# A change to a kernel

A Trainium2 kernel in raw Bass. Each change is traced through the code before it is run; then its result is given, and at the end why.

## The inputs

From the reference program:

~~~python
D_MODEL = 1024
BATCH = 1
SEQ = 512
DEPTH = 2
CHUNK = 64
N_MIXERS = 4
Q_BLOCK = 128
EPS = 1e-6
NEG_INF = -1e30
CONV_WIDTH = 3
MLA_HEADS = 16
MLA_Q_LORA = 256
MLA_KV_LORA = 256
MLA_NOPE = 64
MLA_ROPE = 32
MLA_V = 64
ROPE_THETA = 10000.0
GMLP_BLOCK = 128
GMLP_HALF = 2 * D_MODEL
GMLP_GROUPS = 8
GMLP_GC = GMLP_HALF // GMLP_GROUPS
SWA_WINDOW = 128
WIN_CHUNKS = SWA_WINDOW // CHUNK
WIN_KEYS = WIN_CHUNKS * CHUNK
SWA_Q_HEADS = 16
SWA_KV_HEADS = 4
SWA_GROUP = SWA_Q_HEADS // SWA_KV_HEADS
SWA_HD = 64
REL_BUCKETS = 32
REL_MAX_DIST = 128
FFN_HIDDEN = ((8 * D_MODEL + 3 * 256 - 1) // (3 * 256)) * 256
kernel_name = "hybrid_chunk_causal_interleaved_trunk"
_drawn_inputs = setup_inputs
def setup_inputs(seed: int = 0) -> dict:
    key = jax.random.key(seed)
    ks = iter(jax.random.split(key, 40))
    f32 = jnp.float32
    def w(shape, fan_in):
        return jax.random.normal(next(ks), shape, f32) * fan_in ** -0.5
    def gain(shape):
        return 1.0 + 0.05 * jax.random.normal(next(ks), shape, f32)
    na, nb, ncm, nd = (n_layers_of(m) for m in range(N_MIXERS))
    d = D_MODEL
    return {
        "x": jax.random.normal(next(ks), (BATCH, SEQ, d), f32),
        "norm_mix_g": gain((DEPTH, d)),
        "norm_ffn_g": gain((DEPTH, d)),
        "ffn_w_gate": w((DEPTH, d, FFN_HIDDEN), d),
        "ffn_w_up": w((DEPTH, d, FFN_HIDDEN), d),
        "ffn_w_down": w((DEPTH, FFN_HIDDEN, d), FFN_HIDDEN),
        "final_norm_g": gain((d,)),
        "rel_bias": 0.5 * jax.random.normal(next(ks), (REL_BUCKETS, SWA_Q_HEADS), f32),
        "conv_w_in": w((na, d, 3 * d), d),
        "conv_w": w((na, CONV_WIDTH, d), CONV_WIDTH),
        "conv_w_out": w((na, d, d), d),
        "mla_w_dq": w((nb, d, MLA_Q_LORA), d),
        "mla_q_norm_g": gain((nb, MLA_Q_LORA)),
        "mla_w_uq": w((nb, MLA_Q_LORA, MLA_HEADS * (MLA_NOPE + MLA_ROPE)), MLA_Q_LORA),
        "mla_w_dkv": w((nb, d, MLA_KV_LORA + MLA_ROPE), d),
        "mla_kv_norm_g": gain((nb, MLA_KV_LORA)),
        "mla_w_ukv": w((nb, MLA_KV_LORA, MLA_HEADS * (MLA_NOPE + MLA_V)), MLA_KV_LORA),
        "mla_w_o": w((nb, MLA_HEADS * MLA_V, d), MLA_HEADS * MLA_V),
        "gmlp_w_in": w((ncm, d, 2 * GMLP_HALF), d),
        "gmlp_ln_g": gain((ncm, GMLP_HALF)),
        "gmlp_ln_b": 0.02 * jax.random.normal(next(ks), (ncm, GMLP_HALF), f32),
        "gmlp_w_s": w((ncm, GMLP_GROUPS, GMLP_BLOCK, GMLP_BLOCK), GMLP_BLOCK),
        "gmlp_b_s": gain((ncm, GMLP_GROUPS, GMLP_BLOCK)),
        "gmlp_w_out": w((ncm, GMLP_HALF, d), GMLP_HALF),
        "swa_w_qkv": w((nd, d, (SWA_Q_HEADS + 2 * SWA_KV_HEADS) * SWA_HD), d),
        "swa_sinks": jax.random.normal(next(ks), (nd, SWA_Q_HEADS), f32),
        "swa_w_o": w((nd, SWA_Q_HEADS * SWA_HD, d), SWA_Q_HEADS * SWA_HD),
    }
def setup_inputs(seed=0):
    import zlib
    import numpy as np
    out = dict(_drawn_inputs(seed))
    spreads = {}
    factors = {'mla_q_norm_g': 8.0, 'mla_kv_norm_g': 8.0}
    for name, (base, spread) in spreads.items():
        noise = np.random.default_rng([zlib.crc32(name.encode()), seed]).standard_normal(out[name].shape)
        drawn = base * np.exp(spread * noise) if base else spread * noise
        out[name] = __import__('jax').numpy.asarray(drawn.astype(out[name].dtype))
    for name, factor in factors.items():
        out[name] = (out[name] * factor).astype(out[name].dtype)
    return out
~~~

## The kernel

This version passes the check below. Parts that the changes do not touch are left out, as marked.

~~~python
from contextlib import ExitStack
import concourse.bass as bass
from concourse import mybir
F32 = mybir.dt.float32
F32R = mybir.dt.float32r
ACT = mybir.ActivationFunctionType
ALU = mybir.AluOpType
ds = bass.ds
P = 128
EPS = 1e-6
X_BANK, X_BANKS = 3, 4
STAT_BANK = 7
OPS = 7
X_OF = [0, 1, 2, 3, 5, 4, 6]
def make_plan():
    shape = {
# ... lines 17 to 26 left out
    plan = {"shape": shape, "unit0": {}, "tile0": {}, "home": []}
    slots, prev_unit, nth = [], [], []
    last, count = {}, {}
# ... lines 30 to 47 left out
    after, trigger = {}, -1
# ... lines 49 to 54 left out
def trunk_kernel(nc, w, consts, out):
    x_dram = w["x"].rearrange("b s d -> (b s) d")
    out_dram = out.rearrange("b s d -> (b s) d")
    S, D = x_dram.shape
    F = w["ffn_w_gate"].shape[2]
    DC = D // P
    FC = F // P
    TB = S // P
    HEADS, NOPE, ROPE, VD = 16, 64, 32, 64
# ... lines 64 to 71 left out
    assert (S, D, DC, TB, LC) == (512, 1024, 8, 4, 2) and FC % 2 == 0
    plan = make_plan()
    U0, T0, shape = plan["unit0"], plan["tile0"], plan["shape"]
    quarter = [FC // 4 + (q < FC % 4) for q in range(4)]
# ... lines 76 to 83 left out
    L_OFF = [P * j * (j + 1) // 2 for j in range(TB)]
    L_COLS = L_OFF[-1] + TB * P
    PT_OFF = {0: 0, 1: 512, 3: 896, 2: 1024}
    with ExitStack() as ctx:
# ... lines 88 to 91 left out
        def place(name, dims, dt, offset=None):
            size = 4
            for n in dims[1:]:
                size *= n
            size = -(-size // 32) * 32
            if offset is None:
                offset = cursor[0]
                cursor[0] += size
            assert offset + size <= ARENA
            return nc.alloc_sbuf_tensor_at(name, dims, dt, offset=base + offset), offset, offset + size
        xT, _, _ = place("xT", [P, DC, S], F32)
        hid_lo, HL, HL_END = place("hid_lo", [P, FC, S], F32R)
        hid_hi, HID, HID_END = place("hid_hi", [P, FC, S], F32R)
        xg_hi, XG, _ = place("xg_hi", [P, DC, S], F32R)
        xg_lo, _, XG_END = place("xg_lo", [P, DC, S], F32R)
        wgt_hi, WH, _ = place("wgt_hi", [P, 4, 1024], F32R)
        wgt_lo, WL, _ = place("wgt_lo", [P, 4, 1024], F32R)
        raw, RAW, _ = place("raw", [P, 4, 1024], F32)
        inv, INV, _ = place("inv", [P, S], F32)
        sq, SQ, _ = place("sq", [P, S], F32)
        sq_sum, SQ_SUM, _ = place("sq_sum", [P, S], F32)
        ident_t, _, _ = place("ident", [P, P], F32)
        ident = ident_t[:, :]
        mean_r, _, _ = place("mean", [P, P], F32R)
        mean = mean_r[:, :].bitcast(F32)
        sum_hi, _, _ = place("sum_hi", [P, S], F32R, SQ)
        sum_lo, _, _ = place("sum_lo", [P, S], F32R, SQ_SUM)
        gain, _, _ = place("gain", [P, G_ROWS], F32)
        small, _, _ = place("small", [P, 64], F32)
        _, TMP, TMP_END = place("tmp_region", [P, 3848], F32)
        c_r, _, e = place("c_r", [P, S], F32, TMP)
        x_r, _, e = place("x_r", [P, S], F32, e)
        z, _, e = place("z", [P, S + 2], F32, e)
        cv, _, e = place("cv", [P, S], F32, e)
        y, _, e = place("y", [P, S], F32, e)
        N = S // 2
        x_op, _, e = place("x_op", [P, 2, DC // 2, OPS, N], F32R, XG_END - 8 * DC // 2 * OPS * N)
        x_op_hi, x_op_lo = x_op[:, 0], x_op[:, 1]
        assert e == XG_END
        stage, _, _ = place("stage", [P, OPS + 1, N], F32, HL + DC * S * 4)
        hid, _, _ = place("hid", [P, FC, S], F32, HL)
        pair_raw, _, _ = place("pair_raw", [P, 2, DC, 2 * P], F32, RAW)
        op_w_hi, _, _ = place("op_w_hi", [P, 8, S], F32R, WH)
        op_w_lo, _, _ = place("op_w_lo", [P, 8, S], F32R, WL)
        w_sum, _, e = place("w_sum", [P, 4, S], F32, TMP)
        gate_u2, _, e2 = place("gate_u2", [P, 5, N], F32, e)
        gate, u2 = gate_u2[:, 0:4, :], gate_u2[:, 4, :]
        w_u3, _, e2 = place("w_u3", [P, 2, N], F32, e2)
        s1, _, _ = place("s1", [P, N], F32, WH + OPS * S * 4)
        assert e2 <= TMP_END
        res, _, _ = place("res", [P, S], F32, e)
        h, _, _ = place("h", [P, S], F32, TMP + 3 * S * 4)
        rope_s, _, e = place("rope_s", [P, S], F32, TMP + LC * S * 4)
        k_rope, _, e = place("k_rope", [P, S], F32, e)
        inv_lat, _, e = place("inv_lat", [P, S], F32, e)
        w_rope, _, e = place("w_rope", [P, DC, 2 * ROPE], F32, e)
        assert e <= TMP_END
        lat_square, _, _ = place("lat_square", [P, LC, S], F32, TMP)
        lat_sum_lo, _, e = place("lat_sum_lo", [P, S], F32R, TMP)
        lat_sum_hi, _, _ = place("lat_sum_hi", [P, S], F32R, e)
        lat_eps, _, _ = place("lat_eps", [P, S], F32, SQ)
        lat_mean, _, _ = place("lat_mean", [P, S], F32, SQ_SUM)
        x_nat, _, _ = place("x_nat", [P, TB, D], F32, HID)
        gain_rows, _, _ = place("gain_rows", [P, P], F32, HL)
        LAT = DC
        FREE_HI, FREE_LO = HID + (LAT + 2 * LC) * S * 4, HL + (LAT + 2 * LC) * S * 4
        k_T, _, e = place("k_T", [P, HEADS, S], F32, XG)
        assert e <= XG_END
        q_even, _, _ = place("q_even", [P, PAIRS, S], F32, HID)
        q_odd, _, _ = place("q_odd", [P, PAIRS, S], F32, HL)
        q_Ts = [q_even, q_odd]
        v_nat, _, e = place("v_nat", [P, TB, HEADS * VD], F32, FREE_HI)
        mask, _, e = place("mask", [P, S], F32, e)
        q_sin, _, e = place("q_sin", [P, S], F32, e)
        assert e <= HID_END
        prob, _, e = place("prob", [P, 2, L_COLS], F32, FREE_LO)
        c_kv, _, e2 = place("c_kv", [P, LC, S], F32, e)
        c_q, _, e2 = place("c_q", [P, LC, S], F32, e2)
        q_cos, _, e2 = place("q_cos", [P, S], F32, e2)
        assert e2 <= HL_END
        k_own, _, e2 = place("k_own", [P, S], F32, FREE_LO)
        k_other, _, e2 = place("k_other", [P, S], F32, e2)
        assert e2 <= e
        q_turned, _, _ = place("q_turned", [P, 2, 2, S], F32, TMP)
        prob_T, _, e = place("prob_T", [P, 1, L_COLS], F32, e)
        prob_T2, _, e3 = place("prob_T2", [P, 1, L_COLS], F32, TMP + (5 * S + 8) * 4)
        prob_Ts = [prob_T, prob_T2]
# ... lines 179 to 186 stand in the diff
        low, sums, rec = (small[:, 8 * n:8 * n + 8].rearrange("p (b j) -> p b j", b=2) for n in range(3))
        root_c, inv_c = small[:, 32:32 + TB], small[:, 40:40 + TB]
        inv_col, part_c, ss = small[:, 0:TB], small[:, 8:8 + TB], small[:, 16:16 + TB]
        part_sum = small[:, 24:24 + TB]
        ps = ctx.enter_context(nc.psum_tensor("ps", [P, 8, 512], F32))
        def sem(name):
            return ctx.enter_context(nc.semaphore(name))
        ident_in, tables_in, mix_in, gain_in = sem("ident_in"), sem("tables_in"), sem("mix_in"), sem("gain_in")
        x_in = [sem(f"x_in{c}") for c in range(4)]
        raw_in = [sem(f"raw_in{s}") for s in range(4)]
        w_hi, w_lo, w_used = sem("w_hi"), sem("w_lo"), sem("w_used")
        front_hi, front_lo = sem("front_hi"), sem("front_lo")
        mean_set, z_pad, gain_turned, gain_ready = sem("mean_set"), sem("z_pad"), sem("gain_turned"), sem("gain_ready")
        x_turned, x_copied, sq_other, sq_rest = sem("x_turned"), sem("x_copied"), sem("sq_other"), sem("sq_rest")
        tile_free = sem("tile_free")
        x_hi, x_lo = sem("x_hi"), sem("x_lo")
        sq_zero, sq_new, sq_added = sem("sq_zero"), sem("sq_new"), sem("sq_added")
        sum_hi_done, sum_lo_done = sem("sum_hi_done"), sem("sum_lo_done")
        stat_done, root_done, inv_done = sem("stat_done"), sem("root_done"), sem("inv_done")
        conv_step, y_new, y_hi, y_lo = sem("conv_step"), sem("y_new"), sem("y_hi"), sem("y_lo")
        block_done, x_last, ss_done = sem("block_done"), sem("x_last"), sem("ss_done")
        part_summed, inv_spread, inv_picked = sem("part_summed"), sem("inv_spread"), sem("inv_picked")
        gain_row_in, part_done, last_gained = sem("gain_row_in"), sem("part_done"), sem("last_gained")
        h_new, h_hi, h_lo = sem("h_new"), sem("h_hi"), sem("h_lo")
        xg_new, t_new, x_op_split, x_op_done = sem("xg_new"), sem("t_new"), sem("x_op_split"), sem("x_op_done")
# ... lines 212 to 218 stand in the diff
        log_done, lat_eps_done = sem("log_done"), sem("lat_eps_done")
        lat_hi, lat_lo = sem("lat_hi"), sem("lat_lo")
        k_prod, k_out, v_prod, v_out = sem("k_prod"), sem("k_out"), sem("v_prod"), sem("v_out")
        k_rope_in, q_tables_in = sem("k_rope_in"), sem("q_tables_in")
        q_prod, q_nope, q_rot = sem("q_prod"), sem("q_nope"), sem("q_rot")
        q_rope_in = [sem(f"q_rope_in{pair}") for pair in range(PAIRS)]
        s_prod, s_read, exp_done = sem("s_prod"), sem("s_read"), sem("exp_done")
        rec_done, p_ready, p_turned = sem("rec_done"), sem("p_ready"), sem("p_turned")
        pt_front, pt_back, pv_done = sem("pt_front"), sem("pt_back"), sem("pv_done")
        o_hi, o_lo = sem("o_hi"), sem("o_lo")
        inv_ready = sem("inv_ready")
        out_scaled, out_turned, out_nat, stored = (sem(n) for n in ("out_scaled", "out_turned", "out_nat", "stored"))
        out_final = [sem("out_final_ve"), sem("out_final_sc")]
        passed = {e.engine: sem(f"passed_{n}") for n, e in (("sp", nc.sync), ("pool", nc.gpsimd), ("dve", nc.vector))}
        def wait(eng, semaphore, value):
            if isinstance(value, int) and value <= 0:
                return
            eng.wait_ge(semaphore, value)
# ... lines 237 to 254 left out
        def last_home(part, ext, u):
            c0, n = LAST[u]
            if u < 2:
                return ext[:, c0:c0 + n, :].rearrange("p c m -> p (c m)")
            return part[:, u - 2, 0:n * LW]
        def last_chunk(part, ext, c):
# ... lines 261 to 266 stand in the diff
                return downs[1][:, c0:c0 + n, D - LW:D], n, LW
            if name == "conv_in":
                return conv_in[:, :, ds(i * P + (1, 2, 0)[u] * D, P)], DC, P
            if name in ("conv_out", "mla_out"):
                m = conv_out if name == "conv_out" else w_o
# ... lines 272 to 282 left out
        def unit_numbers(name, i, u):
            ub, n, slots, _, _ = shape[name]
# ... lines 285 to 311 left out
        def unit_hi(eng, name, i, u):
# ... lines 313 to 315 left out
            if name == "last":
                if u >= 2:
                    eng.wait_ge(w_used, U0["down1"] + 2 * 8 + 4 + (u - 2) + 1)
                nc.scalar.activation(last_home(wgt_hi, ext_hi, u), raw[:, s, 0:n * LW], ACT.Copy).then_inc(w_hi, 1)
# ... lines 320 to 328 left out
            for dst, src in split_parts(name, s, n, width, wgt_hi):
                ins = nc.scalar.activation(dst, src, ACT.Copy)
            ins.then_inc(w_hi, 1)
        def unit_lo(eng, name, i, u):
# ... lines 333 to 335 left out
            if name == "last":
                nc.vector.tensor_tensor(last_home(wgt_lo, ext_lo, u), raw[:, s, 0:n * LW],
                                        last_home(wgt_hi, ext_hi, u).bitcast(F32), ALU.subtract).then_inc(w_lo, 1)
                return
            if width == QK:
                nc.vector.tensor_tensor(w_rope[:, :, :], w_rope[:, :, :], gain[:, rows["mix1"]:rows["mix1"] + DC].unsqueeze(2)
                                        .broadcast_to([P, DC, 2 * ROPE]), ALU.mult).then_inc(w_lo, 1)
                return
            for (dst, src), (hi, _) in zip(split_parts(name, s, n, width, wgt_lo),
                                           split_parts(name, s, n, width, wgt_hi)):
                ins = nc.vector.tensor_tensor(dst, src, hi.bitcast(F32), ALU.subtract)
            ins.then_inc(w_lo, 1)
        def prepare(eng, make, name, i, u):
            ub, n, slots, _, _ = shape[name]
            if isinstance(i, int):
                for v in plan["after"].get(U0[name] + ub * i + u, []):
                    make(eng, *plan["home"][v])
# ... lines 353 to 362 stand in the diff
                prev = plan["prev_tile"][T0[name] + tb * i + t]
                if prev is not None:
                    eng.wait_ge(tile_free, prev + 1)
            else:
                wait(eng, tile_free, i * tb + (plan["prev_tile"][T0[name] + tb + t] - tb + 1))
        def chunk_products(name, i, u, ks, ready, ready0, bank=None):
            pe = nc.tensor
            v, s, _, _ = unit_numbers(name, i, u)
            if ks[0] == 0:
                if bank is None:
# ... lines 373 to 376 left out
            hi, lo = (xg_hi, xg_lo) if ready is x_lo else (hid_hi, hid_lo)
            acc = ps[:, shape[name][4][u] if bank is None else bank, :]
            for k in ks:
# ... lines 380 to 384 left out
                ins = product(acc, wgt_hi[:, s, col], wgt_lo[:, s, col], hi[:, k, :], lo[:, k, :],
                              k == 0, k == DC - 1)
            if ks[-1] == DC - 1:
                ins.then_inc(w_used, 1)
        early, late, every = list(range(DC - 1)), [DC - 1], list(range(DC))
        def first_two(name, ready, ready0, norm=None):
            chunk_products(name, 0, 0, early, ready, ready0)
            at = 4 if norm == 2 else 2
            chunk_products(name, 0, 1, early[:at], ready, ready0)
# ... lines 394 to 460 left out
        def make_op_hi(eng, l, i, par, part):
# ... lines 462 to 467 left out
            nc.scalar.activation(four(op_w_hi[:, slots, :]), src, ACT.Copy).then_inc(op_hi, PART_SIZE[part])
# ... lines 469 to 475 left out
        def _(sp):
# ... lines 477 to 533 left out
            sp.wait_ge(stored, 16 * TB)
# ... lines 535 to 542 left out
        def _(pool):
# ... lines 544 to 558 left out
            def add_square(n, m, ready, count):
                wait(pool, ready, count)
                wait(pool, sq_added, m + squares_before(n))
                nc.gpsimd.tensor_tensor(sq[:, :], xT[:, ds(m, 1), :].rearrange("p a s -> p (a s)"),
                                        xT[:, ds(m, 1), :].rearrange("p a s -> p (a s)"), ALU.mult).then_inc(sq_new, 1)
                wait(pool, sq_new, m + (squares_before(n) + 1 - n // 2))
                pool.wait_ge(sq_zero, n // 2 + 1)
                nc.gpsimd.tensor_tensor(sq_sum[:, :], sq_sum[:, :], sq[:, :], ALU.add).then_inc(sq_added, 1)
            def weight_sums(l, i, par):
# ... lines 568 to 574 left out
                nc.gpsimd.tensor_tensor(wide(w_sum, 0), b["A21"], b["A22"], ALU.add).then_inc(sum_done, 1)
# ... lines 576 to 602 left out
            for n, name in ((1, "conv_out"), (2, "down0"), (3, "mla_out"), (4, "down1")):
# ... lines 604 to 611 left out
                else:
                    if n == 4:
                        pool.wait_ge(op_used, op_no(1, PAIRS_F - 1, 1, OPS))
# ... lines 615 to 622 left out
        def _(sc):
# ... lines 624 to 641 left out
            def front_unit_hi(u):
                sc.wait_ge(raw_in[u], 16)
                nc.scalar.activation(wgt_hi[:, u, 0:512], raw[:, u, 0:512], ACT.Copy).then_inc(front_hi, 1)
                nc.scalar.activation(wgt_hi[:, u, 512:1024], raw[:, u, 512:1024], ACT.Copy).then_inc(w_hi, 1)
# ... lines 646 to 670 left out
            def conv_body(i, first=False):
# ... lines 672 to 675 left out
                nc.scalar.activation(chunk(hid_hi, i), y[:, :], ACT.Copy).then_inc(y_hi, 1)
# ... lines 677 to 713 left out
            def ffn(l, n_root):
                def hidden_hi(q):
                    nc.scalar.activation(hid_hi[:, 2 * q:2 * q + 2, :], hid[:, 2 * q:2 * q + 2, :], ACT.Copy).then_inc(h_hi, 2)
# ... lines 717 to 739 left out
                def last_group():
# ... lines 741 to 760 left out
                    sc.wait_ge(op_used, op0 + OPS)
                    for q in range(5, PAIRS_F - 1):
                        hidden_hi(q)
                    sc.wait_ge(c11_done, g + 1)
# ... lines 765 to 863 left out
            def head_out(pair):
                sc.wait_ge(pv_done, pair + 1)
                nc.scalar.activation(hid_hi[:, pair, :], ps[:, 6 + pair % 2, :], ACT.Copy).then_inc(o_hi, 1)
# ... lines 867 to 921 left out
        def _(ve):
# ... lines 923 to 927 left out
            def gain_lo(m, count, g):
                wait(ve, x_hi, count + 1)
                nc.vector.scalar_tensor_tensor(chunk(xg_lo, m), chunk(xT, m), gain[:, ds(m + rows[g], 1)],
                                               chunk(xg_hi, m).bitcast(F32), ALU.mult, ALU.subtract).then_inc(x_lo, 1)
            for m in range(DC):
                ve.wait_ge(x_hi, m + 1)
                nc.vector.scalar_tensor_tensor(xg_lo[:, m, :], ps[:, X_BANK + m % X_BANKS, :],
                                               gain[:, rows["mix0"] + m:rows["mix0"] + m + 1],
                                               xg_hi[:, m, :].bitcast(F32), ALU.mult, ALU.subtract).then_inc(x_lo, 1)
                if m in (0, 3):
# ... lines 938 to 942 left out
                    nc.vector.tensor_tensor(wgt_lo[:, u, 512:1024], raw[:, u, 512:1024],
                                            wgt_hi[:, u, 512:1024].bitcast(F32), ALU.subtract).then_inc(w_lo, 1)
                elif m == 6:
                    unit_lo(ve, *plan["home"][2])
            for n, part in enumerate((x_r, y)):
# ... lines 948 to 950 left out
                nc.vector.tensor_tensor(c_r[:, :], c_r[:, :], part[:, :], ALU.add).then_inc(sq_rest, 1)
# ... lines 952 to 955 left out
            nc.vector.tensor_tensor(c_r[:, :], c_r[:, :], sq_sum[:, :], ALU.add).then_inc(sq_rest, 1)
# ... lines 957 to 964 left out
            def conv_body(i, first=False, bank=0):
# ... lines 966 to 968 left out
                nc.vector.tensor_tensor(c_r[:, :], ps[:, bank, :], inv[:, :], ALU.mult).then_inc(tile_free, 1)
                prepare(ve, unit_lo, "conv_in", i, int(first))
                wait(ve, w_used, unit + 2)
                nc.vector.tensor_tensor(x_r[:, :], ps[:, bank + 1, :], inv[:, :], ALU.mult).then_inc(tile_free, 1)
                wait(ve, tile_free, i * 3 + (T0["conv_in"] + 2))
                nc.vector.tensor_tensor(z[:, 2:S + 2], c_r[:, :], x_r[:, :], ALU.mult).then_inc(conv_step, 1)
                wait(ve, conv_step, step + 1)
                nc.vector.tensor_scalar(cv[:, :], z[:, 2:S + 2], gain[:, ds(i + rows["tap2"], 1)], None,
                                        ALU.mult).then_inc(conv_step, 1)
                wait(ve, conv_step, step + 2)
                nc.vector.scalar_tensor_tensor(x_r[:, :], z[:, 1:S + 1], gain[:, ds(i + rows["tap1"], 1)], cv[:, :],
                                               ALU.mult, ALU.add).then_inc(conv_step, 1)
                wait(ve, conv_step, step + 3)
                nc.vector.scalar_tensor_tensor(cv[:, :], z[:, 0:S], gain[:, ds(i + rows["tap0"], 1)], x_r[:, :],
                                               ALU.mult, ALU.add).then_inc(conv_step, 1)
                prepare(ve, unit_lo, "conv_in", i, 1 + int(first))
                wait(ve, w_used, unit + 3)
                nc.vector.tensor_tensor(c_r[:, :], ps[:, bank + 2, :], inv[:, :], ALU.mult).then_inc(tile_free, 1)
                wait(ve, tile_free, i * 3 + (T0["conv_in"] + 3))
                wait(ve, conv_step, step + 4)
                nc.vector.tensor_tensor(y[:, :], c_r[:, :], cv[:, :], ALU.mult).then_inc(y_new, 1)
# ... lines 990 to 999 left out
            def first_sums(l):
# ... lines 1001 to 1005 left out
                nc.vector.tensor_tensor(wide(w_sum, 0), b["A21"], b["A22"], ALU.add).then_inc(sum_done, 1)
# ... lines 1007 to 1018 left out
            def residual(m, bank, used):
                wait(ve, w_used, used)
                nc.vector.tensor_tensor(chunk(xT, m), ps[:, bank, :], chunk(xT, m), ALU.add).then_inc(tile_free, 1)
            def scaled_residual(l, m, bank, used):
                wait(ve, w_used, used)
                nc.vector.tensor_tensor(res[:, :], ps[:, bank, :], inv[:, :], ALU.mult).then_inc(res_new, 1)
                wait(ve, res_new, m + (DC * l + 1))
                nc.vector.tensor_tensor(chunk(xT, m), res[:, :], chunk(xT, m), ALU.add).then_inc(tile_free, 1)
            def x_op_lo_of(l, c, step, first, last):
                ve.wait_ge(x_op_split, 12 * l + 3 * c + step + 1)
                nc.vector.tensor_tensor(x_op_lo[:, c, first:last, :], stage[:, first + 1:last + 1, :],
                                        x_op_hi[:, c, first:last, :].bitcast(F32), ALU.subtract).then_inc(x_op_done, 1)
            def out_body(name, i):
                l = int(name == "mla_out")
                for u in range(4):
# ... lines 1034 to 1041 left out
                    def add_square():
                        if m:
# ... lines 1044 to 1046 left out
                            nc.vector.tensor_tensor(sq_sum[:, :], sq_sum[:, :], sq[:, :], ALU.add).then_inc(sq_added, 1)
# ... lines 1048 to 1074 left out
            def ffn(l, n_inv):
                def hidden_lo(q):
                    ve.wait_ge(h_hi, FC * l + 2 * q + 2)
                    nc.vector.tensor_tensor(hid_lo[:, 2 * q:2 * q + 2, :], hid[:, 2 * q:2 * q + 2, :],
                                            hid_hi[:, 2 * q:2 * q + 2, :].bitcast(F32), ALU.subtract).then_inc(h_lo, 2)
                quarters = hid[:, :, :].rearrange("p c (h n) -> p (c h) n", h=2)
                def group(i, par, first=False, last=False):
                    g, op0 = group_no(l, i, par), op_no(l, i, par, 0)
                    nxt = None if last and par else after(l, i, par)
                    then = None if last else after(*nxt)
                    b0 = 4 * par
# ... lines 1086 to 1092 left out
                    early = first and par == 0
                    if early:
# ... lines 1095 to 1101 left out
                    wait(ve, op_used, op0 + 5)
# ... lines 1103 to 1105 left out
                    if early:
                        nc.vector.tensor_tensor(to[:, 3, 0:P], ps[:, b0 + 1, 0:P], s1[:, 0:P], ALU.add).then_inc(c11_done, 1)
                        nc.vector.tensor_tensor(to[:, 3, P:N], ps[:, b0 + 1, P:N], s1[:, P:N], ALU.add).then_inc(s1_read, 1)
                        nc.vector.tensor_tensor(u2, ps[:, b0 + 1, N:S], s1[:, :], ALU.add).then_inc(u2_done, 1)
                        weights(1)
                    else:
                        nc.vector.tensor_tensor(to[:, 3, :], ps[:, b0 + 1, 0:N], s1[:, :], ALU.add).then_inc(s1_read, 1)
                        weights(1)
# ... lines 1114 to 1119 stand in the diff
                        for q in range(3, 6):
                            hidden_lo(q)
                    else:
                        weights(2)
                    wait(ve, op_used, op0 + 7)
                    wait(ve, w_u3_done, g + 1)
                    if early:
                        ve.wait_ge(s1_read, g + 1)
                    wait(ve, c11_done, g + 1)
                    nc.vector.tensor_tensor(to[:, 2, :], ps[:, b0 + 3, N:S], w_u3[:, 0, :], ALU.add).then_inc(c12_done, 1)
                    nc.vector.tensor_tensor(to[:, 0:2, :], ps[:, b0 + 2:b0 + 4, 0:N],
                                            w_u3[:, 1, :].unsqueeze(1).broadcast_to([P, 2, N]),
                                            ALU.add).then_inc(set_read, 1)
# ... lines 1133 to 1139 left out
                    if par:
                        wait(ve, act_done, i + (PAIRS_F * l + 1))
                        nc.vector.tensor_tensor(pair, pair, gate, ALU.mult).then_inc(h_new, 1)
                    else:
                        wide_gate = gate.rearrange("p (a h) n -> p a (h n)", a=2)
                        nc.vector.tensor_tensor(wide_gate, wide_gate, inv[:, :].unsqueeze(1).broadcast_to([P, 2, S]),
                                                ALU.mult).then_inc(gate_new, 1)
# ... lines 1147 to 1174 left out
            def v_copy(n):
                if n % TB == TB - 1:
                    ve.wait_ge(w_used, U0["kv_up"] + 2 * (n // TB) + 2)
# ... lines 1178 to 1181 left out
            def add_squares(k):
                ve.wait_ge(lat_sq, LC * (k + 1))
                nc.vector.tensor_tensor(lat_square[:, 0, :], lat_square[:, 0, :], lat_square[:, 1, :],
                                        ALU.add).then_inc(lat_added, 1)
            def latent_mean(k):
                ve.wait_ge(stat_done, 4 + k)
                nc.vector.scalar_tensor_tensor(lat_mean[:, :], ps[:, STAT_BANK, :], float(D // LORA), lat_eps[:, :], ALU.mult,
                                               ALU.add).then_inc(ms_done, 1)
# ... lines 1190 to 1204 left out
            nc.vector.tensor_scalar(lat_eps[:, :], ps[:, STAT_BANK, :], EPS, EPS, ALU.add, ALU.mult).then_inc(lat_eps_done, 1)
# ... lines 1206 to 1210 left out
            for c in range(LC):
                nc.vector.tensor_tensor(c_kv[:, c, :], ps[:, c, :], inv_lat[:, :], ALU.mult).then_inc(lat_scaled, 1)
# ... lines 1213 to 1232 left out
            nc.vector.tensor_tensor(k_rope[NOPE:P, :], k_rope[NOPE:P, :], rope_s[NOPE:P, :], ALU.add).then_inc(rope_step, 1)
            add_squares(1)
            ve.wait_ge(rope_step, 3)
            nc.vector.tensor_tensor(k_rope[NOPE:P, :], k_rope[NOPE:P, :], inv[NOPE:P, :], ALU.mult).then_inc(k_rope_done, 1)
# ... lines 1237 to 1245 left out
            for c in range(LC):
                nc.vector.tensor_tensor(c_q[:, c, :], c_q[:, c, :], inv_lat[:, :], ALU.mult).then_inc(lat_scaled, 1)
# ... lines 1248 to 1254 left out
            def rotate(g):
# ... lines 1256 to 1263 left out
                acc = ps[:, q_bank(g, 0), :]
                nc.vector.tensor_tensor(q_turned[:, g % 2, 0, :], acc, q_cos[:, :], ALU.mult)
                nc.vector.tensor_tensor(q_turned[:, g % 2, 1, :], acc, q_sin[:, :], ALU.mult).then_inc(q_rot, 1)
            def row_low(hd, ns=(0, 1, 2, 3)):
# ... lines 1268 to 1270 left out
                for n in ns:
# ... lines 1272 to 1275 left out
                    bank, col = {3: (0, 0), 1: (2, 0), 2: (1, 0), 0: (1, 384)}[j]
# ... lines 1277 to 1330 left out
            def copy_out(m, bank):
                wait(ve, out_turned, m + 1)
                nc.vector.tensor_copy(o_nat[:, :, ds(m * P, P)],
                                      ps[:, bank, :].rearrange("p (t f) -> p t f", t=TB)).then_inc(out_nat, 1)
            def down1_body(i, first=False):
                for u in range(8):
# ... lines 1337 to 1340 left out
                    if i == 2 and u == 7:
                        prepare(ve, unit_lo, "down1", i, u)
                        prepare(ve, unit_lo, "last", 0, 0)
# ... lines 1344 to 1353 left out
            prepare(ve, unit_lo, "last", 0, 1)
            spread = res[:, :].rearrange("p (t f) -> p t f", t=TB)
            nc.vector.tensor_tensor(spread, inv[:, :].rearrange("p (t f) -> p t f", t=TB),
                                    ident.unsqueeze(1).broadcast_to([P, TB, P]), ALU.mult).then_inc(inv_spread, 1)
            ve.wait_ge(inv_spread, 1)
            nc.vector.reduce_sum(inv_col, spread, axis=mybir.AxisListType.X).then_inc(inv_picked, 1)
# ... lines 1360 to 1363 left out
            nc.vector.reduce_sum(part_sum, ps[:, STAT_BANK, :].rearrange("p (t f) -> p t f", t=TB),
                                 axis=mybir.AxisListType.X).then_inc(part_summed, 1)
            ve.wait_ge(part_summed, 1)
            nc.vector.tensor_scalar(part_c, part_sum, 1.0 / D, EPS, ALU.mult, ALU.add).then_inc(part_done, 1)
            for t in range(TB):
                tail = o_nat[:, t, D - LW:D]
# ... lines 1370 to 1375 stand in the diff
                ve.wait_ge(gain_row_in, 16)
                nc.vector.tensor_tensor(res[:, 0:LW], tail, gain_row[:, :], ALU.mult).then_inc(last_gained, 1)
                ve.wait_ge(root_done, t + 1)
                nc.vector.reciprocal(inv_c[:, t:t + 1], root_c[:, t:t + 1]).then_inc(inv_done, 1)
                ve.wait_ge(inv_done, t + 1)
                ve.wait_ge(last_gained, t + 1)
                nc.vector.tensor_scalar(o_nat[:, t, FRONT:D - LW], o_nat[:, t, FRONT:D - LW], inv_c[:, t:t + 1], None, ALU.mult)
                nc.vector.tensor_scalar(tail, res[:, 0:LW], inv_c[:, t:t + 1], None, ALU.mult).then_inc(out_final[0], 1)
        @block.tensor
        def _(pe):
            def turn_x(m):
# ... lines 1387 to 1390 left out
                for t in range(TB):
# ... lines 1392 to 1422 left out
            def down_unit(name, i, u):
# ... lines 1424 to 1430 left out
                for k in range(n):
                    c = c0 + k
                    if isinstance(i, int) and i == 0 and t == 0:
                        pe.wait_ge(h_lo, l * FC + c + 1)
# ... lines 1435 to 1440 left out
            def hi_of_x(u, k):
                acc, col = front(u, k)
                nc.tensor.matmul(acc, wgt_hi[:, u, col], xg_hi[:, k, :], start=k == 0, stop=False)
            def lo_of_weights(u, k):
                acc, col = front(u, k)
                nc.tensor.matmul(acc, wgt_lo[:, u, col], xg_hi[:, k, :], start=False, stop=False)
            def lo_of_x(u, k):
                acc, col = front(u, k)
# ... lines 1449 to 1491 left out
            for u in range(3):
                chunk_products("conv_in", 1, u, every, x_lo, 0, bank=X_BANK + u)
            later_bodies("conv_in", x_lo, 0, 2)
            wide_phase("conv_out", y_lo, 0)
            def seven_product(l, i, par, p, ks, first=False):
                bank, half = ((0, 0), (2, 0), (1, 1) if first else (0, 0), (2, 1), (1, 0), (3, 1), (3, 0))[p]
                g = group_no(l, i, par)
                if ks[0] == 0:
# ... lines 1500 to 1504 left out
                acc = ps[:, 4 * par + bank, half * N:half * N + N]
                x = X_OF[p]
                if p == 4 and not first:
                    both = ps[:, 4 * par + bank, :].rearrange("p (h n) -> p h n", h=2)
                    for k in ks:
                        nc.tensor.matmul(both, op_w_hi[:, p, k * P:(k + 1) * P], x_op[:, :, k, x, :],
                                         start=k == 0, stop=False)
                    for k in ks:
                        ins = nc.tensor.matmul(acc, op_w_lo[:, p, k * P:(k + 1) * P], x_op_hi[:, k, x, :],
# ... lines 1514 to 1526 stand in the diff
                tile0 = T0[("conv_out", "mla_out")[l]] + 4
                quarters = list(range(DC // 2))
                pe.wait_ge(tile_free, tile0 + 1)
                seven_product(l, 0, 0, 0, quarters, True)
# ... lines 1531 to 1564 left out
            def rope_tile():
                tile_wait(pe, "latent", 0, LC)
                pe.wait_ge(w_lo, U0["latent"] + LC + 1)
                for k in range(DC):
                    for n in range(2):
                        p0, tok = (NOPE, 0)[n], slice(n * N, (n + 1) * N)
# ... lines 1571 to 1599 left out
            def logits(hd):
# ... lines 1601 to 1603 left out
                for n, js in enumerate(((3,), (1,), (2, 0))):
                    if hd:
                        pe.wait_ge(s_read, 3 * (hd - 1) + n + 1)
                    for j in js:
                        W = (j + 1) * P
                        bank, col = {3: (0, 0), 1: (2, 0), 2: (1, 0), 0: (1, 384)}[j]
# ... lines 1610 to 1613 left out
            for half in range(2):
                units = [U0["kv_up"] + 2 * half + n for n in range(2)]
                slot = plan["slots"][units[0]]
                for pair in range(4):
# ... lines 1618 to 1628 left out
                    for c in range(LC):
# ... lines 1630 to 1632 left out
                        wh, wl = (part[:, s, col:col + P] for part in (wgt_hi, wgt_lo))
# ... lines 1634 to 1638 left out
                for b in range(TB):
# ... lines 1640 to 1644 left out
                    tok = slice(b * P, (b + 1) * P)
                    for c in range(LC):
                        vh, vl = (part[:, slot:slot + 2, 512 + c * 256:768 + c * 256] for part in (wgt_hi, wgt_lo))
                        acc = ps[:, 4 + n_v % 3, :].rearrange("p (s n) -> p s n", s=2)
# ... lines 1649 to 1656 left out
            def turn(hd):
# ... lines 1658 to 1661 left out
                for bs in ((0,), (2,), (1, 3)):
                    for b in bs:
                        bank, col = {0: (3, 0), 2: (5, 0), 1: (4, 0), 3: (4, 384)}[b]
# ... lines 1665 to 1686 left out
            pe.wait_ge(v_out, 2 * TB - 2)
# ... lines 1688 to 1692 left out
            pe.wait_ge(v_out, 2 * TB)
# ... lines 1694 to 1709 left out
            def mla_out_products(u, ks):
                pe.wait_ge(o_lo, ks[-1] + 1)
# ... lines 1712 to 1726 left out
            def turn_out(m, buf):
                wait(pe, out_scaled, m + 1)
                wait(pe, out_nat, m)
                for t in range(TB):
                    ins = nc.tensor.transpose(ps[:, 4 + buf, t * P:(t + 1) * P], o_chunk[:, buf, t * P:(t + 1) * P], ident)
                ins.then_inc(out_turned, 1)
            for u in range(8):
                down_unit("down1", 0, u)
            turn_out(0, 0)
            for i in range(1, 3):
                down_tile("down1", i, 0, turn=lambda: turn_out(2 * i - 1, 1))
                down_tile("down1", i, 1, turn=lambda: turn_out(2 * i, 0))
            def turn_rest():
                pe.wait_ge(out_nat, DC - 2)
                for buf in range(2):
                    for t in range(TB):
                        ins = nc.tensor.transpose(ps[:, 4 + buf, t * P:(t + 1) * P],
                                                  xT[:, DC - 2 + buf, t * P:(t + 1) * P], ident)
                    ins.then_inc(out_turned, 1)
                pe.wait_ge(inv_ready, 6)
                pe.wait_ge(sq_added, squares_before(5) - 2)
                for t in range(TB):
                    ins = nc.tensor.transpose(ps[:, STAT_BANK, t * P:(t + 1) * P], sq_sum[:, t * P:(t + 1) * P], ident)
                ins.then_inc(stat_done, 1)
# ... lines 1751 to 1765 stand in the diff
        "mla_w_ukv", "mla_w_o"]
def shape_constants(seq, rope_dim, theta=10000.0):
    import numpy as np
    ident = np.eye(P, dtype=np.float32)
    mask = np.zeros((P, seq), np.float32)
# ... lines 1771 to 1780 left out
def kernel(**inputs):
# ... lines 1782 to 1786 left out
    for name in _INS:
        a = np.ascontiguousarray(inputs[name])
        arrays[f"in_{name}"] = a
        args[name] = nc.dram_tensor(f"in_{name}", a.shape, mybir.dt.from_np(a.dtype), kind="ExternalInput").ap()
    shape = inputs["x"].shape
    table = shape_constants(shape[1], 32)
    arrays["constants"] = table
    consts = nc.dram_tensor("constants", table.shape, F32, kind="ExternalInput").ap()
    out = nc.dram_tensor("out", shape, F32, kind="ExternalOutput").ap()
# ... lines 1796 to 1798 left out
~~~

## The check

Each version is built for the chip and then run in the instruction-level simulator with its race detector on. The run must end, and the outputs must be finite and agree with the reference within bounds. A version can fail by a data race, a semaphore race, a deadlock, NaN or inf, wrong values, a read of memory that it has not written, or a refusal by the build. The simulator fills memory that was never written with NaN and refuses most reads of bytes that still belong to an earlier tile.

## Change 1, to the kernel above

~~~diff
--- before.py
+++ after.py
@@ -179,8 +179,10 @@
         assert e <= HL_END and e3 <= TMP_END
         o_nat, _, e = place("o_nat", [P, TB, D], F32, XG)
         LW = 2 * P
-        ext_hi, _, e = place("ext_hi", [P, 6, LW], F32R, e)
-        ext_lo, _, e = place("ext_lo", [P, 6, LW], F32R, e)
+        ext, _, e = place("ext", [P, 2, 6, LW], F32R, e)
+        ext_hi, ext_lo = ext[:, 0], ext[:, 1]
+        wgt, _, wgt_end = place("wgt", [P, 2, 4, 1024], F32R, WH)
+        assert wgt_end == RAW and 2 * WL == WH + RAW
         gain_row, _, e = place("gain_row", [P, LW], F32, e)
         assert e <= XG_END
         o_chunk, _, e = place("o_chunk", [P, 2, S], F32, TMP)
@@ -212,7 +214,8 @@
         pair_in = [sem("pair_in_gate"), sem("pair_in_up")]
         sum_done, sum_ve, op_hi, op_lo, op_used = sem("sum_done"), sem("sum_ve"), sem("op_hi"), sem("op_lo"), sem("op_used")
         s1_done, s1_read, w_u3_done, c12_done = sem("s1_done"), sem("s1_read"), sem("w_u3_done"), sem("c12_done")
-        c11_done, u2_done = sem("c11_done"), sem("u2_done")
+        tail_half = sem("tail_half")
+        c11_done, u2_done, u2_full = sem("c11_done"), sem("u2_done"), sem("u2_full")
         set_read, gate_new, act_done, res_new = sem("set_read"), sem("gate_new"), sem("act_done"), sem("res_new")
         rope_step, k_rope_done = sem("rope_step"), sem("k_rope_done")
         lat_sq, lat_added, ms_done, lat_scaled = sem("lat_sq"), sem("lat_added"), sem("ms_done"), sem("lat_scaled")
@@ -261,6 +264,10 @@
             if c < 6:
                 return ext[:, c, :]
             return part[:, (c - 6) // 4, (c - 6) % 4 * LW:((c - 6) % 4 + 1) * LW]
+        def last_both(c):
+            if c < 6:
+                return ext[:, :, c, :]
+            return wgt[:, :, (c - 6) // 4, (c - 6) % 4 * LW:((c - 6) % 4 + 1) * LW]
         def source(name, i, u):
             if name == "last":
                 c0, n = LAST[u]
@@ -353,10 +360,10 @@
                 return
             ahead = u + len(set(slots))
             make(eng, name, i + ahead // ub, ahead % ub)
-        def product(acc, wh, wl, xh, xl, first, last, onto=False):
-            nc.tensor.matmul(acc, wh, xh, start=first, stop=False, skip_group_check=onto)
-            nc.tensor.matmul(acc, wh, xl, start=False, stop=False, skip_group_check=onto)
-            return nc.tensor.matmul(acc, wl, xh, start=False, stop=last, skip_group_check=onto)
+        def product(acc, wh, wl, xh, xl, first, last):
+            nc.tensor.matmul(acc, wh, xh, start=first, stop=False)
+            nc.tensor.matmul(acc, wh, xl, start=False, stop=False)
+            return nc.tensor.matmul(acc, wl, xh, start=False, stop=last)
         def tile_wait(eng, name, i, t):
             _, _, _, tb, banks = shape[name]
             if isinstance(i, int):
@@ -1114,6 +1121,9 @@
                         wait(ve, s1_read, g + 1)
                         nc.vector.tensor_tensor(to[:, 3, :], ps[:, b0 + 1, N:S], to[:, 3, :], ALU.add).then_inc(c11_done, 1)
                     wait(ve, u2_done, g + 1)
+                    if not early:
+                        nc.vector.tensor_tensor(u2, ps[:, b0, N:S], u2, ALU.add).then_inc(u2_full, 1)
+                        wait(ve, u2_full, g - l)
                     nc.vector.tensor_tensor(w_u3[:, :, :], ps[:, b0 + 2, :].rearrange("p (h n) -> p h n", h=2),
                                             u2.unsqueeze(1).broadcast_to([P, 2, N]), ALU.add).then_inc(w_u3_done, 1)
                     if nxt is None:
@@ -1370,6 +1380,10 @@
                 ve.wait_ge(out_nat, DC)
                 ve.wait_ge(inv_picked, 1)
                 ve.wait_ge(block_done, t + 1)
+                if t < TB - 1:
+                    nc.vector.scalar_tensor_tensor(tail, ps[:, shape["last"][4][t], LW:2 * LW], inv_col[:, t:t + 1], tail,
+                                                   ALU.mult, ALU.add).then_inc(tail_half, 1)
+                    ve.wait_ge(tail_half, t + 1)
                 nc.vector.scalar_tensor_tensor(tail, ps[:, shape["last"][4][t], 0:LW], inv_col[:, t:t + 1], tail,
                                                ALU.mult, ALU.add).then_inc(x_last, 1)
                 ve.wait_ge(x_last, t + 1)
@@ -1514,13 +1528,27 @@
                                                start=False, stop=k == DC // 2 - 1)
                     ins.then_inc(op_used, 1)
                     return
-                onto = p == 2 and not first
+                if p == 2 and not first:
+                    both = ps[:, 4 * par + bank, :].rearrange("p (h n) -> p h n", h=2)
+                    for k in ks:
+                        wh = op_w_hi[:, p, k * P:(k + 1) * P]
+                        if k == 0:
+                            nc.tensor.matmul(acc, wh, x_op_hi[:, k, x, :], start=False, stop=False, skip_group_check=True)
+                            nc.tensor.matmul(both[:, 1, :], wh, x_op_lo[:, k, x, :], start=True, stop=False,
+                                             skip_group_check=True)
+                        else:
+                            nc.tensor.matmul(both, wh, x_op[:, :, k, x, :], start=False, stop=False, skip_group_check=True)
+                    for k in ks:
+                        ins = nc.tensor.matmul(acc, op_w_lo[:, p, k * P:(k + 1) * P], x_op_hi[:, k, x, :], start=False,
+                                               stop=k == DC // 2 - 1, skip_group_check=True)
+                    ins.then_inc(op_used, 1)
+                    return
                 for k in ks:
                     if first:
                         pe.wait_ge(x_op_done, 12 * l + 3 * k + (1, 1, 2, 2, 3, 3, 3)[p])
                     col = slice(k * P, (k + 1) * P)
                     ins = product(acc, op_w_hi[:, p, col], op_w_lo[:, p, col], x_op_hi[:, k, x, :], x_op_lo[:, k, x, :],
-                                  k == 0 and not onto, k == DC // 2 - 1, onto)
+                                  k == 0, k == DC // 2 - 1)
                 if ks[-1] == DC // 2 - 1:
                     ins.then_inc(op_used, 1)
             def seven_phase(l, norm):
@@ -1751,15 +1779,21 @@
             for t in range(TB):
                 tok = slice(t * P, (t + 1) * P)
                 tile_wait(pe, "last", 0, t)
-                for c in range(FC):
+                both = ps[:, shape["last"][4][t], :].rearrange("p (h m) -> p h m", h=2)
+                for c in range(FC) if t < TB - 1 else ():
                     if t == 0 and c in [c0 for c0, _ in LAST]:
                         pe.wait_ge(w_lo, U0["last"] + [c0 for c0, _ in LAST].index(c) + 1)
+                    nc.tensor.matmul(both, hid_hi[:, c, tok], last_both(c), start=c == 0, stop=False)
+                    if t == 0 and c == 3 * FC // 4:
+                        turn_out(DC - 3, 1)
+                    if t == 1 and c == 3 * FC // 4:
+                        turn_rest()
+                for c in range(FC) if t < TB - 1 else ():
+                    ins = nc.tensor.matmul(both[:, 0, :], hid_lo[:, c, tok], last_chunk(wgt_hi, ext_hi, c), start=False,
+                                           stop=c == FC - 1)
+                for c in range(FC) if t == TB - 1 else ():
                     ins = product(ps[:, shape["last"][4][t], 0:LW], hid_hi[:, c, tok], hid_lo[:, c, tok],
                                   last_chunk(wgt_hi, ext_hi, c), last_chunk(wgt_lo, ext_lo, c), c == 0, c == FC - 1)
-                    if t == 0 and c == FC // 2:
-                        turn_out(DC - 3, 1)
-                    if t == 1 and c == FC // 2:
-                        turn_rest()
                 ins.then_inc(block_done, 1)
 _INS = ["x", "norm_mix_g", "norm_ffn_g", "ffn_w_gate", "ffn_w_up", "ffn_w_down", "final_norm_g", "conv_w_in",
         "conv_w", "conv_w_out", "mla_w_dq", "mla_q_norm_g", "mla_w_uq", "mla_w_dkv", "mla_kv_norm_g",
~~~

### Trace

1. The hunks, in order.
- `ext` [P,2,6,LW] replaces `ext_hi`/`ext_lo`; `wgt` [P,2,4,1024] is placed at WH over `wgt_hi`/`wgt_lo`.
- New semaphores `tail_half`, `u2_full`.
- `last_both(c)` reads `ext` for c<6, `wgt` for c≥6.
- `product` loses `onto`.
- Vector `group`: `u2 += ps[:, b0, N:S]`, then a wait on `u2_full` for `g - l`.
- Vector tail: adds `ps[..., LW:2*LW]` into `tail` for t<3, with `tail_half`.
- `seven_product`, p == 2 and not first: hi products into bank `4*par`, both halves, with new start flags.
- "last" phase: 512-wide matmuls for t<3; `turn_out` and `turn_rest` move from c=11 to c=16.

2. Space and layout. `ext` is 2·6·256·4 = 12288 bytes, the sum of the two 6144-byte tensors it replaces, so `gain_row` does not move. `wgt` is 2·4·1024·4 = 32768 bytes. WL = WH+16384 and RAW = WH+32768, so `wgt_end == RAW` and `2*WL == WH + RAW` both hold. `last_home` applies `rearrange("p c m -> p (c m)")` to `ext[:, 0][:, c0:c0+n, :]`, which is still contiguous.

3. Operands of the last phase. `last_both(c)` for c<6 is [P,2,256] with a step of 1536 elements; for c≥6 the step is 4096. Both stay inside the partition's row and below the 16-bit step limit of 32768. The output `both` is 512 fp32, one bank. FC = 2816/128 = 22, so c=21 gives slot 15//4 = 3 and columns 768:1024, inside `wgt`. All operands are F32R in SBUF, the output fp32 in PSUM.

4. Who writes under the name `wgt`? No printed instruction does: `unit_hi` writes `last_home(wgt_hi, ...)` and `unit_lo` writes `last_home(wgt_lo, ...)`, the same addresses. The bytes are written before the read, since `pe.wait_ge(w_lo, U0["last"] + index + 1)` stands at each c0, and the `w_lo` write itself reads the hi half. Is this a read of another tile's bytes? These are raw placements, and the printed code already crosses names on purpose: `gain_lo` writes `xg_lo` and `hid`/`hid_lo` share HL, with `hidden_lo` reading `hid` and writing `hid_lo` over the same bytes. That shows overlap is tolerated but not a read under a never-written name; the Trainium skill does not say how the simulator keys ownership. This remains a lesser, unproven risk of kind G.

5. Values of the last phase, t<3. c=0 has `start=True` and writes the whole bank, so all 512 columns have their bits set. Later c accumulate hid_hi·w_hi in 0:256 and hid_hi·w_lo in 256:512; the second loop adds hid_lo·w_hi into `both[:, 0, :]`. That gives the three terms of `product`. The vector engine adds each half times `inv_col` after `block_done ≥ t+1`. `tail_half` counts 1, 2, 3 for t = 0, 1, 2 and each wait is t+1, so the second read-modify-write of `tail` is ordered. For t=3 only 0:LW is used, by the old path. This closes.

6. The moved turns. `turn_out(5, 1)` waits on `out_scaled ≥ 6` and `out_nat ≥ 5`; `turn_rest` waits on `out_nat ≥ 6`, `inv_ready`, `sq_added`. They write banks 4, 5 and 7. They were inside the t=0 and t=1 groups before and still are, so bank ownership is the same. Could the later position close a cycle? Between c=11 and c=16 at t=0 the tensor engine may wait on `w_lo` for a further unit, and the vector engine would have to make that unit before the copy that needs `out_turned ≥ 6`. The order of those vector lines is left out.

7. The `u2_full` count. Each layer has one early group (`first and par == 0`). Layer 0: g=0 skips, g=1 raises the count to 1 and waits for 1−0 = 1. With PAIRS_F = 11 there are 22 groups, so g=21 waits for 21. Layer 1: g=22 skips, g=23 raises it to 22 and waits for 23−1 = 22; g=43 waits for 42. The count agrees, and `wait(ve, u2_done, g + 1)` orders the add after the writer of `u2`. The bank read follows `wait(ve, op_used, op0 + 5)`, which covers p=2.

8. The start flags of p == 2, not first. The table gives p=0 → (0,0) and p=2 → (0,0), so both use `acc = ps[:, 4*par, 0:256]`. p=0 runs `product` with `start` on k=0 and leaves its full sum in columns 0:256 with the bits set. The old p=2 added onto it with no start at all. The new sequence, for par=0:
- k=0, first matmul: `acc`, `start=False`. Bits are set, so it adds: 0:256 = P0 + wh0·xh0.
- k=0, second matmul: `both[:, 1, :]`, columns 256:512, `start=True`.
- k=1: `both`, `start=False`, columns 0:512.

Does the `start=True` matmul disturb columns 0:256? The Trainium skill, "PSUM — Partial Sum Buffer", states that a first matmul clears the written-bits over the whole 2 KiB bank on the quadrants it writes, whichever bytes it addresses, and that a later matmul without the flag overwrites where the bit is clear. The weights are 128 columns wide, so all four quadrants are cleared. After the second matmul only 256:512 have bits set; 0:256 keep their data with clear bits.

9. Following it. At k=1 the `both` matmul adds in 256:512 but overwrites 0:256 with wh1·xh1. P0 and wh0·xh0 are lost. k=2 and k=3 add correctly, and the `op_w_lo` loop adds its four terms. No line reseeds 0:256, and `skip_group_check=True` on every one of these matmuls keeps the group check from refusing. The same page warns that no error is raised for this, and that matmuls land in issue order, so the loss occurs on every schedule. It first happens at layer 0, g=1 (i=0, par=1, bank 4), then in every non-early group.

10. Could P0 have been saved earlier? The old code accumulated p=2 onto p=0 so that the sum P0+P2 is read from `ps[:, b0, 0:N]`; the writer of `u2` for non-early groups is among the lines left out, but the new add of `ps[:, b0, N:S]` into `u2` shows `u2` takes this bank's sum. Even if P0 were read separately, wh0·xh0, a quarter of the leading term of P2, is gone. `u2` feeds `w_u3`, then `to[:, 0:3]`, so gate and up values are off at order one, yet finite.

11. Races from the new half. Columns N:S of bank b0 are now written at p=2 and read by the vector engine after p=4. p=5 and p=6 write bank b0+3, so no same-bank overlap arises. The next write of bank b0 comes two groups later; the read precedes, through `u2_full`, the instructions that raise `w_u3_done` and `set_read`. The tensor engine's waits at `ks[0] == 0` are left out.

12. Weighing. The overwrite of steps 8 to 10 is certain from printed lines and the simulator follows the written-bits. The read under the name `wgt` comes later in the run and is only possible; the ordering questions of steps 6 and 11 rest on unseen lines. The forecast is a run that ends with finite outputs far from the reference.

Verdict before the run: it gives wrong values (chance of passing: 7 in 100).

### Result

The version read memory that it had not written, or went out of bounds.

~~~text
RuntimeError: Attempt to read data for sbuf tensor wgt_112 (id: 70) accessed memory that's potentially conflicting with
  - wgt_hi_54 (line 101, 
~~~

## Trying a fix

Step 4 found it: the read through `wgt` (`wgt_112`) meets bytes written as `wgt_hi` (`wgt_hi_54`); the message is cut after line 101. One allocation must own both halves, as `x_op` does. Steps 8 and 9 name a hidden second fault, the `start=True`; mended too.

~~~diff
--- before.py
+++ after.py
@@ -105,6 +105,7 @@
         xg_hi, XG, _ = place("xg_hi", [P, DC, S], F32R)
         xg_lo, _, XG_END = place("xg_lo", [P, DC, S], F32R)
-        wgt_hi, WH, _ = place("wgt_hi", [P, 4, 1024], F32R)
-        wgt_lo, WL, _ = place("wgt_lo", [P, 4, 1024], F32R)
+        wgt, WH, wgt_end = place("wgt", [P, 2, 4, 1024], F32R)
+        wgt_hi, wgt_lo = wgt[:, 0], wgt[:, 1]
+        WL = WH + 4 * 1024 * 4
         raw, RAW, _ = place("raw", [P, 4, 1024], F32)
         inv, INV, _ = place("inv", [P, S], F32)
@@ -182,5 +183,4 @@
         ext, _, e = place("ext", [P, 2, 6, LW], F32R, e)
         ext_hi, ext_lo = ext[:, 0], ext[:, 1]
-        wgt, _, wgt_end = place("wgt", [P, 2, 4, 1024], F32R, WH)
         assert wgt_end == RAW and 2 * WL == WH + RAW
         gain_row, _, e = place("gain_row", [P, LW], F32, e)
@@ -1533,10 +1533,5 @@
                     for k in ks:
                         wh = op_w_hi[:, p, k * P:(k + 1) * P]
-                        if k == 0:
-                            nc.tensor.matmul(acc, wh, x_op_hi[:, k, x, :], start=False, stop=False, skip_group_check=True)
-                            nc.tensor.matmul(both[:, 1, :], wh, x_op_lo[:, k, x, :], start=True, stop=False,
-                                             skip_group_check=True)
-                        else:
-                            nc.tensor.matmul(both, wh, x_op[:, :, k, x, :], start=False, stop=False, skip_group_check=True)
+                        nc.tensor.matmul(both, wh, x_op[:, :, k, x, :], start=False, stop=False, skip_group_check=True)
                     for k in ks:
                         ins = nc.tensor.matmul(acc, op_w_lo[:, p, k * P:(k + 1) * P], x_op_hi[:, k, x, :], start=False,
~~~

Writes and wide reads now share one allocation, with the same 32768 bytes and addresses. The start of p=0 clears the written-bits of its whole bank and sets only 0:256 again, so p=2 without a start adds there and overwrites 256:512 at k=0. Risks are a left-out line that needs `wgt_hi` as a tensor, ownership where `op_w_hi` shares bytes, and a simulator that clears only the addressed columns. The wide products otherwise keep the three terms. Chance of passing: 75 in 100.

The patched version passed the check.

The run confirms the two mends together: one allocation for both halves of `wgt`, and no `start=True` at p == 2. It tests neither alone, and the patched version was not run on a chip. For the refused read the patch changes only which allocation owns the bytes: the addresses and the instructions of the last phase stay as they were, so that part quiets the check alone. Dropping the `start=True` removes the fault that a chip would meet. The wide products stay in both phases, the placement assert stays, and no wait is added.

## Why change 1 failed

The rule comes from the check's description and the message, not from a skill page: the simulator refuses most reads through one tensor of bytes that still belong to another. Before the change, `last_chunk(wgt_hi, ext_hi, c)` and `last_chunk(wgt_lo, ext_lo, c)` read under the names that wrote. For c < 6 the wide read uses `ext`, written through its own slices, so the refusal likely comes at t=0, c=6.

Only the checker objects to this read: the bytes are those the original kernel read, behind the same `pe.wait_ge(w_lo, ...)`.

The second fault's rule is in the Trainium skill, "PSUM — Partial Sum Buffer": a start clears the written-bits of the whole bank on the quadrants written. The old p == 2 products had no start, and this protected p=0's sum. That fault would harm a chip; its effect on the outputs was not run by itself.

The trace in hindsight. Step 4 reached the cause, "No printed instruction does", then called it "a lesser, unproven risk". The check's description already stated the refusal, and neither of the step's examples shows that such a read is allowed. The first is wrong as an example: `gain_lo` writes `xg_lo` under its own name and crosses no names. The second does share bytes, but `hid` appears to be written under its own name before `hidden_lo` reads it, though the lines that define the written views are left out.

Step 12 then ranked by time of occurrence: the read "comes later in the run and is only possible". In this kernel finite wrong values such as these stop nothing and are compared only after the run ends, so a refused read anywhere is met first.

Steps 8 and 9 agree with the skill page on the second fault, which no run showed by itself. The patched version lacks it: outside the first group of each layer every p == 2 matmul has `start=False`, adding in 0:256 and, at k=0, overwriting 256:512, whose bits p=0's start left clear.

To carry over. When a change places a new SBUF tensor over existing ones to get a wider view, check that the bytes are written under that new name before its first read; if only the old names write them, the simulator refuses most reads of them. Rank such a refusal above a fault that only gives finite wrong values, since those are compared after the run ends.
